# A change to a kernel

A Trainium2 kernel in Tile. Each change is traced through the code before it is run; then its result is given, and at the end why.

## The inputs

From the reference program:

~~~python
D_MODEL = 1024
BATCH = 1
SEQ = 1024
DEPTH = 1
D_MIX = D_MODEL
POOL_WINDOWS = (2, 4, 8, 16)
POOL_GROUPS = len(POOL_WINDOWS)
POOL_CH = 64
POOL_WIDTH = POOL_GROUPS * POOL_CH
MAX_WIN = max(POOL_WINDOWS)
HGRN_WIDTH = D_MIX - POOL_WIDTH
HGRN_HEAD_DIM = 128
HGRN_HEADS = HGRN_WIDTH // HGRN_HEAD_DIM
CHUNK = 64
D_FF = 4 * D_MODEL
RMS_EPS = 1e-5
IN_WIDTH = POOL_WIDTH + 4 * HGRN_WIDTH
kernel_name = "hymba_pool_hgrn2_hybrid"
_drawn_inputs = setup_inputs
def setup_inputs(seed: int = 0) -> dict:
    key = jax.random.key(seed)
    ks = jax.random.split(key, 12)
    f32 = jnp.float32
    x = jax.random.normal(ks[0], (BATCH, SEQ, D_MODEL), f32)
    norm_mix_g = 1.0 + 0.05 * jax.random.normal(ks[1], (DEPTH, D_MODEL), f32)
    w_in = jax.random.normal(ks[2], (DEPTH, D_MODEL, IN_WIDTH), f32) * D_MODEL ** -0.5
    pool_w = jax.random.normal(ks[3], (DEPTH, POOL_GROUPS, POOL_CH, POOL_CH), f32) * POOL_CH ** -0.5
    pool_scale = 1.0 + 0.1 * jax.random.normal(ks[4], (DEPTH, POOL_WIDTH), f32)
    hgrn_lb_logits = 0.5 * jax.random.normal(ks[5], (DEPTH, HGRN_WIDTH), f32)
    hgrn_norm_g = 1.0 + 0.05 * jax.random.normal(ks[6], (DEPTH, HGRN_WIDTH), f32)
    w_out = jax.random.normal(ks[7], (DEPTH, D_MIX, D_MODEL), f32) * D_MIX ** -0.5
    norm_mlp_g = 1.0 + 0.05 * jax.random.normal(ks[8], (DEPTH, D_MODEL), f32)
    w_up = jax.random.normal(ks[9], (DEPTH, D_MODEL, D_FF), f32) * D_MODEL ** -0.5
    w_down = jax.random.normal(ks[10], (DEPTH, D_FF, D_MODEL), f32) * D_FF ** -0.5
    final_norm_g = 1.0 + 0.05 * jax.random.normal(ks[11], (D_MODEL,), f32)
    return {"x": x, "norm_mix_g": norm_mix_g, "w_in": w_in, "pool_w": pool_w,
            "pool_scale": pool_scale, "hgrn_lb_logits": hgrn_lb_logits,
            "hgrn_norm_g": hgrn_norm_g, "w_out": w_out, "norm_mlp_g": norm_mlp_g,
            "w_up": w_up, "w_down": w_down, "final_norm_g": final_norm_g}
def setup_inputs(seed=0):
    import zlib
    import numpy as np
    out = dict(_drawn_inputs(seed))
    spreads = {}
    factors = {}
    for name, (base, spread) in spreads.items():
        noise = np.random.default_rng([zlib.crc32(name.encode()), seed]).standard_normal(out[name].shape)
        drawn = base * np.exp(spread * noise) if base else spread * noise
        out[name] = __import__('jax').numpy.asarray(drawn.astype(out[name].dtype))
    for name, factor in factors.items():
        out[name] = (out[name] * factor).astype(out[name].dtype)
    return out
~~~

## The kernel

This version passes the check below. Parts that the changes do not touch are left out, as marked.

~~~python
from contextlib import ExitStack
import numpy as np
import concourse.bass as bass
import concourse.tile as tile
from concourse import mybir
from concourse.masks import make_identity
from concourse._compat import with_exitstack
F32 = mybir.dt.float32
F32R = mybir.dt.float32r
BF16 = mybir.dt.bfloat16
U8 = mybir.dt.uint8
AF = mybir.ActivationFunctionType
ALU = mybir.AluOpType
P = 128
S = 1024
D = 1024
NT = S // P
KT = D // P
POOL_W = 256
HW = 768
NH = 6
D_FF = 4096
EPS = 1e-5
WINDOWS = (2, 4, 8, 16)
PAD = 16
FILL = 160
STAGES = ("near", "middle", "far", "keys", "updates", "output")
LAGS = {48: (5, 14, 8, 4, 1, 9), 64: (6, 19, 10, 0, 16, 10), 96: (6, 19, 10, 0, 18, 14)}
LAGS = {steps: dict(zip(STAGES, lags)) for steps, lags in LAGS.items()}
FIRST_LAG = 9
WARM_UP = 8
MIX_ORDER = (2, 3, 4, 5, 6, 0, 1, 7)
LEVELS = (1, 2, 4, 8, 16, 32)
TRIO = 3
FIRST_ORDER = (1, 2, 5, 6, 3, 7, 4)
ORDER = (1, 5, 6, 3, 7, 2, 4)
DOWN_ORDER = (1, 5, 3, 6, 7, 2, 4)
UP_GROUPS = D_FF // (4 * P)
DOWN_GROUPS = UP_GROUPS // 2
def storage_tile(chunk):
    return chunk // 2 + chunk % 2 * (NT // 2)
def storage_rows():
    order = np.empty((NT, P), np.int64)
    for c in range(NT):
        chunk = np.arange(c * P, (c + 1) * P)
        order[storage_tile(c)] = chunk[::-1] if c % 2 else chunk
    return order.reshape(S)
@with_exitstack
# ... lines 49 to 67 left out
):
    nc = tc.nc
    pe, act, dve, pool = nc.tensor, nc.scalar, nc.vector, nc.gpsimd
    const = ctx.enter_context(tc.tile_pool(name="const", bufs=1))
    small = ctx.enter_context(tc.tile_pool(name="small", bufs=4))
    filler = ctx.enter_context(tc.tile_pool(name="filler", bufs=1))
    filler.tile([P, FILL], U8, name="filler")
    big = ctx.enter_context(tc.tile_pool(name="big", bufs=4))
    psd = tc.alloc_tile_pool(name="psd", bufs=3, space=bass.MemoryType.PSUM)
    pss = tc.alloc_tile_pool(name="pss", bufs=2, space=bass.MemoryType.PSUM)
    psm = tc.alloc_tile_pool(name="psm", bufs=3, space=bass.MemoryType.PSUM)
    dram = ctx.enter_context(tc.tile_pool(name="dram", bufs=1, space=bass.MemoryType.DRAM))
    def spill(shape, name):
        return dram.tile(shape, F32, name=name, tag=name)
    def dense_ps(name):
        return psd.tile([P, 512], F32, tag="dense", name=name)
    def score_ps(name):
        return pss.tile([P, 512], F32, tag="score", name=name)
    def misc_ps(name):
        return psm.tile([P, 512], F32, tag="misc", name=name)
    ident = const.tile([P, P], F32, name="ident")
    make_identity(nc, ident)
    nhalf = const.tile([P, NT], F32, name="nhalf")
    pool.memset(nhalf, -0.5)
    junk = const.tile([P, 512], BF16, name="junk")
    def bcast_row(row, name):
        t = const.tile([P, D], F32, tag="gb", name=name)
        nc.sync.dma_start(t, row.partition_broadcast(P))
        return t
    def split(hi, lo, src):
        act.copy(hi, src)
        dve.tensor_tensor(out=lo, in0=src, in1=hi.bitcast(F32), op=ALU.subtract)
    def mm3(ps, lhs, rhs, start, stop, goes_on=False):
        (lh, ll), (rh, rl) = lhs, rhs
        pe.matmul(ps, lh, rh, start=start, stop=False, skip_group_check=goes_on)
        pe.matmul(ps, lh, rl, start=False, stop=False, skip_group_check=goes_on)
        pe.matmul(ps, ll, rh, start=False, stop=stop, skip_group_check=goes_on)
    def rstd_of(ss, n, width, small, name):
        ms = small.tile([P, n], F32, tag="ms", name=f"ms_{name}")
        dve.tensor_scalar(ms, ss, 1.0 / width, EPS, op0=ALU.mult, op1=ALU.add)
        r = small.tile([P, n], F32, tag="rstd", name=f"rstd_{name}")
        pool.tensor_tensor(out=r, in0=ms, in1=nhalf[:, :n], op=ALU.pow)
        return r
    def transposed(src, hi, lo, col, name):
        for b in range(2):
            pt = misc_ps(f"pt_{name}_{b}")
            for j in range(4):
                pe.transpose(pt[:, j * P:(j + 1) * P], src[:, (4 * b + j) * P:(4 * b + j + 1) * P], ident)
            pv = pt.rearrange("p (j t) -> p j t", j=4)
            split(hi[:, 4 * b:4 * b + 4, col:col + P], lo[:, 4 * b:4 * b + 4, col:col + P], pv)
    B = 32
    def blocks_turned(dst, src):
        dve.transpose(dst, src.rearrange("p n (b i) -> p b n i", i=B))
    def blocks_moved(dst, src, name):
        n = src.shape[2] * B
        t = spill([P, 4 * n], name)
        nc.sync.dma_start(t, src.rearrange("p b n i -> p (b n i)"))
        tv = t.rearrange("(a j) (b x) -> b j a x", a=4, b=4)
        for b in range(4):
            nc.sync.dma_start(dst[b * B:(b + 1) * B], tv[b])
    def big_pair(name):
        return [
            tuple(big.tile([P, KT, 512], F32R, tag="big", name=f"{name}_{part}{h}") for part in ("hi", "lo"))
            for h in range(2)
        ]
    wring = {"raw": [], "split": [], "n": 0}
    wring["split"] += [ctx.enter_context(tc.tile_pool(name="wsplit", bufs=4))]
    wraw = tc.alloc_tile_pool(name="wraw", bufs=2)
    wring["raw"] += [wraw]
    def load_w(src, shape, name, queue=nc.sync, raw=None, parts=split):
        n = wring["n"]
        wring["n"] += 1
        if raw is None:
            raw = wring["raw"][n % len(wring["raw"])].tile([P, *shape], F32, tag="raw", name=f"raw_{name}")
        queue.dma_start(raw, src)
        pool_ = wring["split"][n % len(wring["split"])]
        hi = pool_.tile([P, *shape], F32R, tag="whi", name=f"whi_{name}")
        lo = pool_.tile([P, *shape], F32R, tag="wlo", name=f"wlo_{name}")
        parts(hi, lo, raw)
        return hi, lo
    w_in_v = w_in[0].rearrange("(j p) c -> p j c", p=P)
    w_up_v = w_up[0].rearrange("(j p) c -> p j c", p=P)
    mixp = tc.alloc_tile_pool(name="mixp", bufs=2, side="right")
    def mix_tile(n, name):
        return mixp.tile([P, S], F32, tag="mix" if n < NH - 2 else "late", name=name, bufs=NH - 2 if n < NH - 2 else 2)
    mix = [None] * KT
    with ExitStack() as pa:
        cmix = pa.enter_context(tc.tile_pool(name="cmix", bufs=1))
        dmask = cmix.tile([P, 32], U8, name="dmask")
        lmask = cmix.tile([P, (len(LEVELS) - 1) * 2, 16], U8, name="lmask")
        ones = cmix.tile([P, 32], F32, name="ones")
        pconst = cmix.tile([P, 2, PAD + 1], F32, name="pconst")
        g1 = cmix.tile([P, KT], F32, name="g1")
        pscale = cmix.tile([P, 2], F32, name="pscale")
        hg = cmix.tile([P, NH], F32, name="hg")
        lbl = cmix.tile([P, NH], F32, name="lbl")
        lb = cmix.tile([P, NH], F32, name="lb")
        om = cmix.tile([P, NH], F32, name="om")
        pw = cmix.tile([P, 2, 64], F32, name="pw")
        pws = [cmix.tile([P, 2, P], F32R, name=f"pw_{part}") for part in ("hi", "lo")]
        ha = pa.enter_context(tc.tile_pool(name="ha", bufs=2))
        HALF = S // 2
        V0 = POOL_W + 2 * HW
        def strided(t, offset, dims):
            ap = t[:, :] if len(t.shape) == 2 else t.rearrange("p a b -> p (a b)")
            return bass.AP(ap.tensor, ap.offset + offset, [ap.ap[0], *[list(d) for d in dims]])
        def queries(t, m):
            return strided(t, m, [(HALF - m, 2), (2 * m, HALF // (2 * m)), (1, m)])
        def keys(t, m):
            return strided(t, 0, [(HALF + m, 2), (2 * m, HALF // (2 * m)), (1, m)])
        def sibling(t, of_keys, m):
            n = HALF // m
            off, step = (1, n - 1) if of_keys else (0, n + 1)
            return strided(t, off, [(step, 2), (2, n // 2), (0, m)])
        VC = TRIO * P
        def v_weights(trio):
            c0 = V0 + trio * VC
            return [load_w(w_in_v[:, 2 * b:2 * b + 2, c0:c0 + VC], [2, VC], f"v{trio}_{b}") for b in range(KT // 2)]
        warm = small.tile([P, 1], F32, tag="ss", name="warm")
# ... lines 187 to 192 left out
        def load_rows(i):
            t = mix_tile(i % NH, f"xn_{i}")
            nc.sync.dma_start(t, x[0, i * P:(i + 1) * P, :])
            return t
        scores = ha.tile([P, NT, P], F32, name="scores", tag="scores", bufs=1)
        within = ha.tile([P, NT, 32], F32, name="within", tag="within", bufs=1)
        hT = big_pair("hT")
        vts = {}
# ... lines 201 to 204 left out
        rms_col = const.tile([P, NT], F32, name="rms_col")
        rms_row = const.tile([P, S], F32, tag="gb", name="rms_row")
        def xt_hi(h, j):
            act.activation(hT[h][0][:, j, :], xts[h, j], AF.Copy, scale=g1[:, j:j + 1])
        def xt_lo(h, j):
            dve.scalar_tensor_tensor(
                out=hT[h][1][:, j, :], in0=xts[h, j], scalar=g1[:, j:j + 1], in1=hT[h][0][:, j, :].bitcast(F32),
                op0=ALU.mult, op1=ALU.subtract,
            )
        def load_xt(h, tags):
            for j in range(KT):
                if j % 2 == 0:
                    t = ha.tile([P, 2, HALF], F32, tag=tags[j // 2][0], name=f"xt_{h}_{j // 2}", bufs=tags[j // 2][1])
                nc.sync.dma_start(t[:, j % 2, :], x_t_v[:, j, h * HALF:(h + 1) * HALF])
                xts[h, j] = t[:, j % 2, :]
                yield j
        def first_V(h, ws, place):
            banks = [(score_ps if i == 3 else place)(f"ps_v0_{h}_{i}") for i in range(4)]
            for j in range(KT):
                (wh, wl), b = ws[j // 2], j % 2
                for parts in (((0, wh), (0, wl)), ((1, wh),)):
                    for i in range(4):
                        for part, w in parts:
                            pe.matmul(
                                banks[i][:, :VC], hT[h][part][:, j, i * P:(i + 1) * P], w[:, b, :],
                                start=j == 0 and part == 0 and w is wh, stop=j == KT - 1 and part == 1,
                            )
                yield
            return banks
        def row_scales(h, tiles):
            ss = small.tile([P, 4], F32, tag="sso", name=f"ssx_{h}")
            for i, t in enumerate(tiles):
                squares = ha.tile([P, D], BF16, tag="pair", name=f"squares_{h}_{i}", bufs=3)
                act.activation(squares, t, AF.Square, accum_out=ss[:, i:i + 1])
                yield
            ms = small.tile([P, 4], F32, tag="ms", name=f"msx_{h}")
# ... lines 241 to 243 left out
            rb = ha.tile([P, 4, P], F32, tag="pair", name=f"rb_{h}", bufs=3)
            dve.tensor_copy(rb, r[:, :, None].to_broadcast([P, 4, P]))
            yield
            pt = score_ps(f"pt_rms_{h}")
# ... lines 248 to 250 left out
        def finish(work):
            while True:
                try:
                    next(work)
                except StopIteration as end:
                    return end.value
        def values(trio):
            for hd in range(TRIO * trio, TRIO * (trio + 1)):
                vts[hd] = ha.tile([P, NT, P], F32, tag="V", name=f"V_{hd}", bufs=4)
# ... lines 260 to 273 left out
        def scaled_V(trio, ps, i):
            for n in range(TRIO):
                act.activation(
                    vts[TRIO * trio + n][:, i, :], ps[:, n * P:(n + 1) * P], AF.Copy, scale=rms_col[:, i:i + 1]
                )
        def col_tile(c0, name, raw=None, parts=split):
            return load_w(w_in_v[:, :, c0:c0 + P], [KT, P], name, raw=raw, parts=parts)
        def dense_T(dst, w, h, name):
            ps = dense_ps(f"ps_{name}_{h}")
            for j in range(KT):
                mm3(ps, (w[0][:, j, :], w[1][:, j, :]), (hT[h][0][:, j, :], hT[h][1][:, j, :]), j == 0, j == KT - 1)
                yield
            rv, pv = rms_row[:, h * HALF:(h + 1) * HALF], ps
            if len(dst.shape) == 3:
                rv, pv = rv.rearrange("p (c t) -> p c t", t=P), pv.rearrange("p (c t) -> p c t", t=P)
            dve.tensor_tensor(out=dst, in0=pv, in1=rv, op=ALU.mult)
            return ps
        def gated(t, w, h, name, weights=None):
            sl = t[:, h * HALF:(h + 1) * HALF]
            ps = yield from dense_T(sl, w, h, name)
            act.activation(ps, sl, AF.Sigmoid)
            if weights is None:
                dve.tensor_tensor(out=sl, in0=ps, in1=sl, op=ALU.mult)
            else:
                dve.scalar_tensor_tensor(out=sl, in0=ps, scalar=weights, in1=sl, op0=ALU.mult, op1=ALU.mult)
        def forget(f, k, w, h, hd):
            f, k = (t[:, h * HALF:(h + 1) * HALF] for t in (f, k))
            yield from dense_T(k, w, h, f"f{hd}")
            act.activation(f, k, AF.Sigmoid)
            act.activation(k, k, AF.Sigmoid, scale=-1.0)
            act.mul(k, k, om[:, hd:hd + 1])
            pool.tensor_scalar(f, f, om[:, hd:hd + 1], lb[:, hd:hd + 1], op0=ALU.mult, op1=ALU.add)
        def head_tiles(hd):
            return [ha.tile([P, S], F32, tag=tag, name=f"{tag}_{hd}", bufs=1 if tag == "F" else 2) for tag in "QFK"]
        def gate_input(hd):
            return ha.tile([P, S], F32, tag="G", name=f"g_{hd}", bufs=1)
        def q_weights(hd, raw=None, parts=split):
            return col_tile(POOL_W + hd * P, f"q_{hd}", raw, parts)
        def f_weights(hd, raw=None, parts=split):
            return col_tile(POOL_W + HW + hd * P, f"f{hd}", raw, parts)
        def early_raw(tag, name):
            return ha.tile([P, KT, P], F32, tag=tag, name=f"raw_{name}", bufs=1)
        def column_sums(ps, terms, cols):
            for g in range(4):
                pe.matmul(ps[g * 32:(g + 1) * 32, cols], ones, terms[:, :, g, :], start=True, stop=True)
        def hgrn(hd, q, f, k, vt):
            sc = scores
            d0 = ha.tile([P, S], F32, tag="pair", name=f"d0_{hd}", bufs=3)
            dve.tensor_tensor(out=d0, in0=q, in1=k, op=ALU.mult)
            dve.tensor_tensor(out=q, in0=q, in1=f, op=ALU.mult)
            d1 = ha.tile([P, HALF], F32, tag="pair", name=f"d1_{hd}", bufs=3)
# ... lines 325 to 327 left out
            dec = ha.tile([P, S], F32, tag="T", name=f"dec_{hd}", bufs=1)
            t_m, off = deepen(q, k, f, dec, 0, 1)
            def pairs_of(m):
                kq = ha.tile([P, 2, HALF], F32, tag="pair", name=f"kq_{hd}_{m}", bufs=3)
                ks, qs = kq[:, 0, :], kq[:, 1, :].rearrange("p (a j x) -> p a j x", a=2, x=P // 2)
                act.copy(qs.rearrange("p a j (n m) -> p a (j n) m", m=m), queries(q, m))
                act.copy(strided(ks, 0, [(m, 2), (2 * m, HALF // (2 * m)), (1, m)]), keys(k, m))
                return ks, qs
            def products_of(m, ks, qs, ps, off):
                w = max(32, 2 * m)
                for c in range(NT // 2):
                    for g in range(P // w):
                        pe.matmul(
                            strided(ps[g * w:(g + 1) * w], off + c * w // 2, [(2 * w, 2), (1, w // 2)]),
                            ks[:, c * P + g * w:c * P + (g + 1) * w], qs[:, :, c, g * w // 2:(g + 1) * w // 2],
                            start=True, stop=True,
                        )
            def take(m, ps, off):
                dve.copy_predicated(
                    strided(within, m, [(P - m, 2), (32, NT // 2), (2 * m, 16 // m), (1, m)]),
                    strided(lmask, 32 * LEVELS.index(m), [(16, 2), (0, NT // 2), (m, 16 // m), (1, m)]),
                    ps[:, off:off + 128].rearrange("p (a j n m) -> p a j n m", a=2, j=NT // 2, m=m),
                )
            ps = score_ps(f"sc_{hd}_near")
# ... lines 352 to 356 left out
            dve.copy_predicated(
                within, dmask[:, None, :].to_broadcast([P, NT, 32]), ps[:, :256].rearrange("p (c x) -> p c x", x=32)
            )
            take(1, ps, 256)
            take(2, ps, 384)
            kqs = []
            for m in (4, 8, 16):
                t_m, off = deepen(q, k, t_m, dec, off, m // 2)
                kqs.append(pairs_of(m))
            yield "middle"
            ps = score_ps(f"sc_{hd}_middle")
            for n, m in enumerate((4, 8, 16)):
# ... lines 369 to 371 left out
            for g in range(4):
                pr = slice(g * 32, (g + 1) * 32)
                act.copy(sc[pr, :, pr], within[pr])
            t_m, off = deepen(q, k, t_m, dec, off, 16)
            kq = pairs_of(32)
            t_m, off = deepen(q, k, t_m, dec, off, 32)
            yield "far"
            ps = score_ps(f"sc_{hd}_32")
            products_of(32, *kq, ps, 0)
# ... lines 381 to 390 left out
                pe.matmul(
                    ps[a:a + 64, i * 64:(i + 1) * 64], k[:, i * P + a:i * P + a + 64],
                    q[:, i * P + 64 - a:i * P + P - a], start=True, stop=True,
                )
            act.copy(sc[:64, :4, 64:], ps[:64, :256].rearrange("p (c t) -> p c t", c=4))
            act.copy(sc[64:, 4:, :64], ps[64:, 256:].rearrange("p (c t) -> p c t", c=4))
            t_m, off = deepen(q, k, t_m, dec, off, 64)
            kn = ha.tile([P, NT, P], F32, tag="Kn", name=f"kn_{hd}", bufs=1)
            st = ha.tile([P, NT, P], F32, tag="S", name=f"st_{hd}", bufs=1)
            yield "keys"
            by_blocks = hd in (TRIO - 1, TRIO)
            if by_blocks:
                turned = ha.tile([P, 4, NT - 1, B], F32, tag="pair", name=f"turned_k_{hd}", bufs=3)
                blocks_turned(turned, k[:, :(NT - 1) * P].rearrange("p (c t) -> p c t", t=P))
                kb = kn.rearrange("p c t -> p (c t)")[:, :(NT - 1) * P].rearrange("p (a x) -> p a x", a=4)
                blocks_moved(kb, turned, f"k_{hd}")
            for b in range(0 if by_blocks else 2):
                pt = misc_ps(f"ptk_{hd}_{b}")
                for c in range(4 - b):
# ... lines 410 to 414 left out
            for b in range(2):
                pu = misc_ps(f"pu_{hd}_{b}")
                for c in range(4 - b):
                    i = 4 * b + c
                    cs = slice(c * P, (c + 1) * P)
                    if not by_blocks:
                        pe.matmul(pu[:, cs], kn[:, i, :], vt[:, i, :], start=True, stop=True)
                        continue
# ... lines 423 to 425 left out
            for c in range(NT - 1):
                i, nxt = storage_tile(c), storage_tile(c + 1)
                u = pus[i // 4][:, (i % 4) * P:(i % 4 + 1) * P]
                if c == 0:
                    dve.tensor_copy(st[:, nxt, :], u)
                else:
                    dve.scalar_tensor_tensor(
                        out=st[:, nxt, :], in0=st[:, i, :], scalar=t_m[:, i:i + 1], in1=u, op0=ALU.mult, op1=ALU.add,
                    )
            yield "output"
            on = ha.tile([P, NT, P], F32, tag="Kn", name=f"on_{hd}", bufs=1)
            for b in range(2):
# ... lines 438 to 443 left out
                ss = small.tile([P, 4], F32, tag="sso", name=f"sso_{hd}_{b}")
                for c in range(4):
                    act.activation(junk[:, :P], po[:, c * P:(c + 1) * P], AF.Square, accum_out=ss[:, c:c + 1])
                r = rstd_of(ss, 4, P, small, f"o_{hd}_{b}")
                dve.tensor_tensor(
                    out=on[:, 4 * b:4 * b + 4, :], in0=po.rearrange("p (c t) -> p c t", c=4),
                    in1=r[:, :, None].to_broadcast([P, 4, P]), op=ALU.mult,
                )
            if hd == NH - 1:
                return on
            turned = ha.tile([P, 4, NT, B], F32, tag="S", name=f"turned_{hd}", bufs=1)
            blocks_turned(turned, on)
            ont = ha.tile([P, 4, NT * B], F32, tag="Kn", name=f"onT_{hd}", bufs=1)
            blocks_moved(ont, turned, f"on_{hd}")
            return ont
        def deepen(q, k, t_m, dec, off, m):
            n = S // (2 * m)
            dve.tensor_tensor(out=queries(q, m), in0=queries(q, m), in1=sibling(t_m, False, m), op=ALU.mult)
            dve.tensor_tensor(out=keys(k, m), in0=keys(k, m), in1=sibling(t_m, True, m), op=ALU.mult)
            tv = t_m.rearrange("p (n two) -> p n two", two=2)
            nxt = dec[:, off:off + n]
            dve.tensor_tensor(out=nxt, in0=tv[:, :, 0], in1=tv[:, :, 1], op=ALU.mult)
            return nxt, off + n
        def mixed(hd, on, gate, place=misc_ps):
            t = mix_tile(hd, f"mix_{2 + hd}")
            mix[2 + hd] = t
            if hd < NH - 1:
                by_quarter = "p (c a i) -> p a c i"
                dve.tensor_tensor(
                    out=t.rearrange(by_quarter, a=4, i=B), in0=on.rearrange("p a (c i) -> p a c i", i=B),
                    in1=gate.rearrange(by_quarter, a=4, i=B), op=ALU.mult,
                )
                return
            for b in range(2):
                pt = place(f"pto_{hd}_{b}")
                for c in range(4):
                    pe.transpose(pt[:, c * P:(c + 1) * P], on[:, 4 * b + c, :], ident)
                sl = slice(b * 512, (b + 1) * 512)
                dve.tensor_tensor(out=t[:, sl], in0=pt, in1=gate[:, sl], op=ALU.mult)
        def by_chunk(ap, h):
            v = ap.rearrange("p (c two t) -> p c two t", two=2, t=P)[:, :, h, :]
            return v[:, :, ::-1] if h else v
        def pool_input(kt, wins):
            u = ha.tile([P, S], F32, tag="GQ"[kt], name=f"u_{kt}", bufs=1 + kt)
            w = col_tile(kt * P, f"pool{kt}")
            ready_w["g"] = gate_weights(NH - 2 + kt)
            for h in range(2):
                yield from dense_T(by_chunk(u, h), w, h, f"pool{kt}")
# ... lines 492 to 506 left out
            parts = [wring["split"][0].tile([P, S], F32R, tag=f"w{part}", name=f"w{part}_win_{kt}") for part in ("hi", "lo")]
# ... lines 508 to 511 left out
        def pool_output(kt, u):
            t = ha.tile([P, S], F32, tag="V", name=f"mix_{kt}", bufs=4)
            for b in range(2):
                ps = score_ps(f"psp_{kt}_{b}")
                mm3(ps, [w[:, kt, :] for w in pws], [part[:, b * 512:(b + 1) * 512] for part in u], True, True)
                for h in range(2):
                    c0 = h * 512 + b * 256
                    act.mul(
                        t[:, c0:c0 + 256].rearrange("p (c t) -> p c t", t=P), by_chunk(ps, h), pscale[:, kt:kt + 1]
                    )
            mix[kt] = t
        def gate_weights(hd):
            return col_tile(POOL_W + 3 * HW + hd * P, f"g_{hd}")
        def gate(hd):
            gates[hd] = g = gate_input(hd)
            wg = ready_w.pop("g", None) or gate_weights(hd)
            for h in range(2):
                yield from gated(g, wg, h, f"g_{hd}", hg[:, hd:hd + 1])
        def beside(hd):
            if hd == TRIO:
                yield from gate(hd - 1)
            if hd + 1 < NH:
                heads[hd + 1] = q, f, k = head_tiles(hd + 1)
                wq = ready_w.pop("q", None) or q_weights(hd + 1)
                for h in range(2):
                    yield from gated(q, wq, h, f"q_{hd + 1}")
                wf = ready_w.pop("f", None) or f_weights(hd + 1)
                for h in range(2):
                    yield from forget(f, k, wf, h, hd + 1)
            if hd == TRIO - 1:
                yield from dense_V(1)
            elif hd + 2 < NH:
                yield from gate(hd)
            elif hd + 1 < NH:
                pooled[0] = yield from pool_input(0, [mix_tile(NH - 1, f"win{n}_0") for n in range(2)])
            else:
                wins = [ha.tile([P, S], F32, tag=tag, name=f"win{tag}_1", bufs=n) for tag, n in (("K", 2), ("F", 1))]
                yield from gate(hd - 1)
                pool_output(0, pooled[0])
                pooled[1] = yield from pool_input(1, wins)
                work = gate(hd)
                for _ in range(KT + KT // 2):
                    yield next(work)
                pool_output(1, pooled[1])
                yield from work
        heads, gates, pooled, ready_w, xts, w0 = {}, {}, {}, {}, {}, []
        def steps(work, n=KT):
            for _ in range(n):
                next(work)
        later = []
        def put_off(*split_of):
            later.append(split_of)
        with tc.manual_schedule(engines={mybir.EngineType.PE, mybir.EngineType.DVE, mybir.EngineType.Activation}):
            for j in load_xt(0, (("Q", 2), ("Q", 2), ("K", 2), ("K", 2))):
                xt_hi(0, j)
                if j % 2 == 0:
                    raw = wraw.tile([P, 2, VC], F32, tag="raw", name=f"raw_v0_{j // 2}")
                    w0.append([wring["split"][0].tile([P, 2, VC], F32R, tag=f"w{part}", name=f"w{part}_v0_{j // 2}") for part in ("hi", "lo")])
                n = 1 if j < 2 else 2 if j % 2 == 0 else 0
                if n:
                    ks = slice(j % 2, j % 2 + n)
# ... lines 573 to 586 left out
            mx = small.tile([P, NH], F32, tag="lbt", name="lb_shift")
            dve.tensor_tensor(out=mx, in0=lbl, in1=lbl, op=ALU.subtract)
            ex = small.tile([P, NH], F32, tag="lbt", name="lb_exp")
            act.activation(ex, mx, AF.Exp)
            rc = small.tile([P, NH], F32, tag="lbt", name="lb_rcp")
            dve.reciprocal(rc, ex)
            sm = small.tile([P, NH], F32, tag="lbt", name="lb_soft")
            dve.tensor_tensor(out=sm, in0=ex, in1=rc, op=ALU.mult)
            dve.tensor_tensor(out=lb, in0=sm, in1=sm, op=ALU.subtract)
            dve.tensor_scalar(om, lb, -1.0, 1.0, op0=ALU.mult, op1=ALU.add)
            heads[0] = q, f, k = head_tiles(0)
            values(0)
            scales = [row_scales(h, xns[4 * h:4 * h + 4]) for h in range(2)]
            steps(scales[0], 5)
            split(*later.pop(0))
            for i, ps in enumerate(vps):
                scaled_V(0, ps, i)
            vps = finish(first_V(1, w0, misc_ps))
            split(*later.pop(0))
            steps(scales[1], 5)
            finish(scales[0])
            for i, ps in enumerate(vps):
                scaled_V(0, ps, 4 + i)
            pool.memset(ones, 1.0)
            mraw = ha.tile([P, len(LEVELS) * 2 + 1, 32], mybir.dt.int32, tag="Kn", name="mraw", bufs=1)
# ... lines 612 to 626 left out
            for n in range(2):
                for e in range(2):
                    nc.sync.dma_start(pw[e * 64:(e + 1) * 64, n, :], pool_w[0, 2 * n + e])
            chain = hgrn(0, *heads[0], vts[0])
            stage = next(chain)
        for e in range(2):
            pr = slice(e * 64, (e + 1) * 64)
            split(*(w[pr, :, pr] for w in pws), pw[pr])
        with tc.manual_schedule(engines={mybir.EngineType.PE}):
            for hd in range(NH):
                work = beside(hd)
                lags = LAGS[{TRIO - 1: 96, TRIO: 64}.get(hd, 48)]
                if hd:
                    chain = hgrn(hd, *heads[hd], vts[hd])
                    stage = next(chain)
                while stage:
                    for _ in range(lags[stage] + (FIRST_LAG if hd == 0 and stage == "near" else 0)):
                        next(work, None)
                    if stage == "middle" and hd:
                        mixed(hd - 1, on, gates[hd - 1])
                    try:
                        stage = next(chain)
                    except StopIteration as end:
                        on, stage = end.value, None
                finish(work)
        def row_block(src, r0, n, c0, name):
            return load_w(src[r0 * P:(r0 + n) * P, c0:c0 + 512].rearrange("(j p) c -> p j c", p=P), [n, 512], name)
        ws = [None] * (KT // 2)
        mT = big_pair("mT")
        def mix_split(h, j):
            split(mT[h][0][:, j, :], mT[h][1][:, j, :], mix[j][:, h * 512:(h + 1) * 512])
        def first_operands(js):
            for j in js:
                if ws[j // 2] is None:
                    ws[j // 2] = row_block(w_out[0], j // 2 * 2, 2, 0, f"wo_0_{j // 2}")
                mix_split(0, j)
        for pool_ in (psm, pss, psd):
            pool_.release()
        psb = ctx.enter_context(tc.tile_pool(name="psb", bufs=8, space=bass.MemoryType.PSUM, reuse_waits="tile"))
        def bank(name):
            return psb.tile([P, 512], F32, tag="bank", name=name)
        def products_out(banks, weight, js):
            for j in js:
                for i, ps in banks.items():
                    m, c = mT[i // 4], i % 4 * P
                    mm3(ps, (m[0][:, j, c:c + P], m[1][:, j, c:c + P]), weight(j), j == MIX_ORDER[0], j == MIX_ORDER[-1])
        def left_weight(j):
            hi, lo = ws[j // 2]
            return hi[:, j % 2, :], lo[:, j % 2, :]
        with tc.manual_schedule(engines={mybir.EngineType.PE}):
# ... lines 677 to 679 left out
            with tc.manual_schedule(engines={mybir.EngineType.DVE, mybir.EngineType.Activation}):
                first_operands(MIX_ORDER[3:-1])
                mixed(NH - 1, on, gates[NH - 1], bank)
                first_operands(MIX_ORDER[-1:])
                products_out(first_rows, left_weight, MIX_ORDER[3:])
# ... lines 685 to 687 left out
    big2 = ctx.enter_context(tc.tile_pool(name="big2", bufs=3, side="right", reuse_waits="tile"))
    def pair_of(pool_, name):
        t = pool_.tile([P, 2, 4, 512], F32R, tag="big", name=name)
        return t[:, 0], t[:, 1]
    def sub(out_, a, b):
        dve.tensor_tensor(out=out_, in0=a, in1=b, op=ALU.subtract)
    def add(out_, a, b):
        dve.tensor_tensor(out=out_, in0=a, in1=b, op=ALU.add)
    ctx.enter_context(tc.manual_schedule(engines={mybir.EngineType.PE}))
    x_mid = [spill([P, D], f"x_mid{i}") for i in range(NT)]
    rawp = tc.alloc_tile_pool(name="rawp", bufs=2, reuse_waits="tile")
    sums = tc.alloc_tile_pool(name="sums", bufs=2, reuse_waits="tile")
    quadp = tc.alloc_tile_pool(name="quadp", bufs=4, reuse_waits="tile")
    with ExitStack() as pb:
        g2 = bcast_row(norm_mlp_g, "g2")
        xs = {}
        for n, (pool_, tag) in enumerate(((rawp, "raw"), (rawp, "raw"), (sums, "sum"), (sums, "sum"))):
            t = pool_.tile([P, 2, 512], F32, tag=tag, name=f"xl_{n}")
            xs[2 * n, 0], xs[2 * n + 1, 0] = t[:, 0], t[:, 1]
        wo1 = [pair_of(big2, f"wo_1_{b}") for b in range(2)]
        for b in range(2):
            raw = quadp.tile([P, 4, 512], F32, tag="quad", name=f"raw_wo_1_{b}")
# ... lines 710 to 715 left out
        def right_weight(j):
            hi, lo = wo1[j // 4]
            return hi[:, j % 4, :], lo[:, j % 4, :]
        def rstd_of_parts(parts, name):
            for n, ss in enumerate(parts):
                t = small.tile([P, 1], F32, tag="part", name=f"ms{n}_{name}", bufs=8)
                if n == 0:
                    dve.tensor_scalar(t, ss, 1.0 / D, EPS, op0=ALU.mult, op1=ALU.add)
                else:
                    dve.scalar_tensor_tensor(out=t, in0=ss, scalar=1.0 / D, in1=ms, op0=ALU.mult, op1=ALU.add)
                ms = t
            r = small.tile([P, 1], F32, tag="rstd", name=f"rstd_{name}")
            pool.tensor_tensor(out=r, in0=ms, in1=nhalf[:, :1], op=ALU.pow)
            return r
        quad = {k: quadp.tile([P, 4, 512], F32, tag="quad", name=f"quad_{k[0]}{k[1]}") for k in ((0, 1), (1, 0), (0, 0), (1, 1))}
        sss = [small.tile([P, 2], F32, tag="ss2", name=f"ss2_{i}", bufs=8) for i in range(NT)]
        def rows_out(i, dh, ps):
            xh, cs = xs[i, dh], slice(dh * 512, (dh + 1) * 512)
            add(xh, ps, xh)
            act.activation(junk, xh, AF.Square, accum_out=sss[i][:, dh:dh + 1])
            nc.gpsimd.dma_start(x_mid[i][:, cs], xh)
        def rows_normed(i):
            r = rstd_of_parts([sss[i][:, e:e + 1] for e in range(2)], f"n2_{i}")
            for dh in range(2):
                cs = slice(dh * 512, (dh + 1) * 512)
                dve.scalar_tensor_tensor(out=hns[i][:, cs], in0=xs[i, dh], scalar=r, in1=g2[:, cs], op0=ALU.mult, op1=ALU.mult)
        def mlp_input(i):
            for dh in range(2):
                pt = bank(f"pt_h2_{i}_{dh}")
                for j in range(4):
                    pe.transpose(pt[:, j * P:(j + 1) * P], hns[i][:, (4 * dh + j) * P:(4 * dh + j + 1) * P], ident)
                c = i % 4 * P
                act.copy(quad[dh, i // 4][:, :, c:c + P], pt.rearrange("p (j t) -> p j t", j=4))
        h2 = {}
        def operand(n, pool_, src):
            h2[n] = pair_of(pool_, f"h2op_{n}")
            split(*h2[n], src)
        def hi_part(hi, lo, src):
            act.copy(hi, src)
        def lo_part(hi, lo, src):
            dve.tensor_tensor(out=lo, in0=src, in1=hi.bitcast(F32), op=ALU.subtract)
        def mixed_blocks(i, between=lambda: None):
            b11, b12, b21, b22 = (quad[k][:, :, i % 4 * P:(i % 4 + 1) * P] for k in ((0, 0), (0, 1), (1, 0), (1, 1)))
            sub(b11, b12, b11)
            part = *(t[:, :, i % 4 * P:(i % 4 + 1) * P] for t in h2[5]), b11
            hi_part(*part)
            between()
            lo_part(*part)
            sub(b11, b22, b11)
            sub(b12, b22, b12)
            sub(b21, b21, b11)
        def product_out(i, dh):
            ps = bank(f"ps_o_{dh}_{i}")
            products_out({i: ps}, right_weight if dh else left_weight, MIX_ORDER)
            rows_out(i, dh, ps)
        for i, ps in first_rows.items():
            rows_out(i, 0, ps)
        for i in range(2, NT):
            product_out(i, 0)
        his = [wring["split"][0].tile([P, D], F32, tag="whi", name=f"hn_{n}") for n in range(2)]
        los = [wring["split"][0].tile([P, 2, 512], F32, tag="wlo", name=f"xr_{n}") for n in range(2)]
# ... lines 777 to 792 left out
        def up_raw(g, fh, dk, rawp):
            t = rawp.tile([P, 4, 256], F32, tag="raw", name=f"raw_wu_{g}_{fh}{dk}")
            c0 = (2 * g + fh) * 256
            nc.sync.dma_start(t, w_up_v[:, 4 * dk:4 * dk + 4, c0:c0 + 256])
            return t
        def up_sum(g, n, w, s):
            if n == 5:
                s[0] = sums.tile([P, 4, 256], F32, tag="sum", name=f"wsum_{g}")
                add(s[0], w[1, 0], w[1, 1])
            elif n == 6:
                sub(s[0], s[0], w[0, 0])
            elif n == 3:
                sub(s[0], w[0, 1], s[0])
            elif n == 7:
                s[1] = sums.tile([P, 4, 256], F32, tag="sum", name=f"wdif_{g}")
                sub(s[1], w[0, 0], w[1, 0])
            return {1: w[0, 0], 2: w[0, 1], 3: s.get(0), 4: w.get((1, 1)), 5: s.get(0), 6: s.get(0), 7: s.get(1)}[n]
        def up_split(g, n):
            pool_ = wring["split"][0]
            return tuple(pool_.tile([P, 4, 256], F32R, tag=f"w{part}", name=f"w{part}_wu_{g}_{n}") for part in ("hi", "lo"))
        def up_weights(g, n, w, s):
            src = up_sum(g, n, w, s)
            hi, lo = up_split(g, n)
            split(hi, lo, src)
            return hi, lo
        def up_product(n, weights, ps, fresh):
            hi, lo = weights
            for e in range(2):
                fc = slice(e * P, (e + 1) * P)
                for k in range(4):
                    mm3(
                        ps[e], (hi[:, k, fc], lo[:, k, fc]), (h2[n][0][:, k, :], h2[n][1][:, k, :]),
                        fresh and k == 0, k == 3, not fresh,
                    )
                yield e
        def up_banks(g, key):
            return [bank(f"ps_u{key}_{g}_{e}") for e in range(2)]
# ... lines 830 to 835 left out
        def first_operand(n):
            pool_, src = places_first[n]
            h2[n] = pair_of(pool_, f"h2op_{n}")
            return *h2[n], src
        def first_weights(n):
            src = up_sum(0, n, w_first, s_first)
            split_first[n] = up_split(0, n)
            return *split_first[n], src
# ... lines 844 to 846 left out
        for _ in up_product(1, split_first[1], first["a"], True):
# ... lines 848 to 859 left out
        for _ in up_product(2, split_first[2], first["b"], True):
            pass
        def up_group(g, order):
# ... lines 863 to 869 left out
            def quarter(name):
                place = {"h11": 0, "h22": 0, "h12": 1, "hs3": 1, "hs2": 2, "h21": 3, "hs4": 3}[name]
                if place not in pairs:
                    pairs[place] = [quadp.tile([P, 2, 2, 512], F32, tag="quad", name=f"hid_{g}_{place}"), 0]
                t, n = pairs[place]
                pairs[place][1] += 1
                return t[:, n]
            def relu2(t):
                dve.scalar_tensor_tensor(out=t, in0=t, scalar=0.0, in1=t, op0=ALU.max, op1=ALU.mult)
            def keep(n, t):
                nc.gpsimd.dma_start(store[n][:, at, :], t)
# ... lines 881 to 893 left out
            def drain(n):
                for e in range(2):
                    sums_out(n, e, banks[bank_of[n]][e])
            def run(n):
                key = bank_of[n]
                fresh = key not in banks
                if fresh:
                    banks[key] = up_banks(g, key)
                weights = ready[n] if n in ready else up_weights(g, n, w, s)
                return up_product(n, weights, banks[key], fresh)
# ... lines 904 to 955 left out
    with ExitStack() as pd:
        hraw = pd.enter_context(tc.tile_pool(name="hraw", bufs=3, reuse_waits="tile"))
        big3 = pd.enter_context(tc.tile_pool(name="big3", bufs=2, reuse_waits="tile"))
# ... lines 959 to 961 left out
        def squares(i, cs):
            ss = small.tile([P, 1], F32, tag="ss3", name=f"ss3_{i}_{cs.start}", bufs=16)
            act.activation(junk[:, :cs.stop - cs.start], xs[i][:, cs], AF.Square, accum_out=ss)
            return ss
        def right_half(i, y):
            ss = small.tile([P, 1], F32, tag="part", name=f"ss_{i}", bufs=8)
            dve.tensor_scalar(ss, squares(i, slice(512, D)), 1.0 / D, EPS, op0=ALU.mult, op1=ALU.add)
            sss[i] = ss
            ys[i] = y
            dve.tensor_tensor(out=y[:, 512:], in0=xs[i][:, 512:], in1=gf[:, 512:], op=ALU.mult)
        def row_scale(i, ss):
            ms = small.tile([P, 1], F32, tag="ms", name=f"ms_n3_{i}")
            dve.tensor_scalar(ms, ss, 1.0 / D, sss[i], op0=ALU.mult, op1=ALU.add)
            r = small.tile([P, 1], F32, tag="rstd", name=f"rstd_n3_{i}")
            pool.tensor_tensor(out=r, in0=ms, in1=nhalf[:, :1], op=ALU.pow)
            return r
        def left_rows(i, r):
            dve.scalar_tensor_tensor(out=ys[i][:, :512], in0=xs[i][:, :512], scalar=r, in1=gf[:, :512], op0=ALU.mult, op1=ALU.mult)
            nc.sync.dma_start(out[0, i * P:(i + 1) * P, :512], ys[i][:, :512])
        def last_rows(i, r):
            y, n = ys[i], 704
            dve.tensor_scalar(y[:, :n], y[:, :n], r, None, op0=ALU.mult)
            nc.sync.dma_start(out[0, i * P:(i + 1) * P, :n], y[:, :n])
            act.mul(y[:, n:], y[:, n:], r)
            act.dma_start(out[0, i * P:(i + 1) * P, n:], y[:, n:])
        def weighted(i, cs):
            dve.tensor_tensor(out=ys[i][:, cs], in0=xs[i][:, cs], in1=gf[:, cs], op=ALU.mult)
        def right_rows(i, r):
            act.mul(ys[i][:, 512:], ys[i][:, 512:], r)
            act.dma_start(out[0, i * P:(i + 1) * P, 512:], ys[i][:, 512:])
        def load_group(g):
            w, held = [], []
            for h in range(2):
                pool_ = big3 if g else places.pop(0)
                held.append(pool_)
                t = pool_.tile([P, 4, D], F32, tag="big", name=f"raw_wd_{g}_{h}")
                for e in range(2):
                    nc.sync.dma_start(t[:, 2 * e:2 * e + 2, :], w_down_v[:, 2 * g + e, h])
                w.append(t)
            return w, held
        def weights(w, n):
            w11, w12, w21, w22 = (t[:, :, s * 512:(s + 1) * 512] for t in w for s in range(2))
            if n == 5:
                sub(w11, w12, w11)
            elif n == 6:
                sub(w12, w22, w12)
                sub(w22, w22, w11)
            elif n == 4:
                sub(w21, w21, w22)
            return {1: w11, 2: w21, 3: w22, 4: w21, 5: w11, 6: w22, 7: w12}[n]
        def operands(g, n):
            if n == DOWN_ORDER[0]:
                groups[g] = load_group(g)
                if g == 0:
                    for i in range(NT):
                        xs[i] = wring["split"][0].tile([P, D], F32, tag=("whi", "wlo")[i % 2], name=f"x_{i}")
                        nc.sync.dma_start(xs[i], x_mid[i])
            raw = hraw.tile([P, 4, 512], F32, tag="hraw", name=f"hraw_{g}_{n}")
# ... lines 1020 to 1053 left out
        for at, (g, n) in enumerate(products[:-2]):
# ... lines 1055 to 1057 left out
            if last and n == 6:
                rows = [groups[g][0][0], places.pop(0).tile([P, 4, D], F32, tag="big", name="y")]
# ... lines 1060 to 1065 left out
        with tc.manual_schedule(engines={mybir.EngineType.DVE, mybir.EngineType.Activation, mybir.EngineType.Pool}):
# ... lines 1067 to 1069 left out
            for (g, n), (pools, a, b) in zip(products[-2:], ((pools, a, b), ahead)):
                for i, cs in product(g, n, a, b):
                    if cs.stop == 256:
# ... lines 1073 to 1075 left out
                        both = small.tile([P, 1], F32, tag="part", name=f"ss_{i}_left", bufs=8)
# ... lines 1077 to 1079 left out
                    if cs.start == 256:
                        ss = small.tile([P, 1], F32, tag="ss3", name=f"ss3_{i}_last", bufs=16)
# ... lines 1082 to 1095 left out
_INS = [
# ... lines 1097 to 1099 left out
_BY_COLUMN = ["norm_mix_g", "pool_scale", "hgrn_lb_logits", "hgrn_norm_g"]
_OUTS = [((1, S, D), "float32")]
# ... lines 1102 to 1115 left out
def kernel(**inputs):
# ... lines 1117 to 1129 left out
    for name, a in {**given, **_constants()}.items():
        arrays[f"in_{name}_dram"] = a
        args.append(nc.dram_tensor(f"in_{name}_dram", a.shape, _mybir.dt.from_np(a.dtype), kind="ExternalInput").ap())
    for i, (shape, dtype) in enumerate(_OUTS):
        dt = _mybir.dt.from_np(np.dtype(dtype))
        args.append(nc.dram_tensor(f"out_{i}_dram", shape, dt, kind="ExternalOutput").ap())
# ... lines 1136 to 1140 left out
~~~

## The check

Each version is built for the chip and then run in the instruction-level simulator with its race detector on. The run must end, and the outputs must be finite and agree with the reference within bounds. A version can fail by a data race, a semaphore race, a deadlock, NaN or inf, wrong values, a read of memory that it has not written, or a refusal by the build. The simulator fills memory that was never written with NaN and refuses most reads of bytes that still belong to an earlier tile. Tile gives a tile its slot at its first write; tiles of one tag take their slots in the order in which the code first writes them, while other ready work may be reordered; a deadlock over slots is found when the kernel is built.

## Change 1, to the kernel above

~~~diff
--- before.py
+++ after.py
@@ -25,8 +25,12 @@
 PAD = 16
 FILL = 160
 STAGES = ("near", "middle", "far", "keys", "updates", "output")
-LAGS = {48: (5, 14, 8, 4, 1, 9), 64: (6, 19, 10, 0, 16, 10), 96: (6, 19, 10, 0, 18, 14)}
-LAGS = {steps: dict(zip(STAGES, lags)) for steps, lags in LAGS.items()}
+LAGS = (
+    (5, 14, 8, 4, 1, 9), (0, 14, 8, 0, 16, 9), (0, 19, 10, 0, 18, 14), (0, 12, 10, 0, 20, 17), (0, 11, 8, 0, 16, 10),
+    (0, 11, 8, 4, 1, 9),
+)
+LAGS = [dict(zip(STAGES, lags)) for lags in LAGS]
+TURNED_KEYS = range(1, NH - 1)
 FIRST_LAG = 9
 WARM_UP = 8
 MIX_ORDER = (2, 3, 4, 5, 6, 0, 1, 7)
@@ -394,11 +398,12 @@
                 )
             act.copy(sc[:64, :4, 64:], ps[:64, :256].rearrange("p (c t) -> p c t", c=4))
             act.copy(sc[64:, 4:, :64], ps[64:, 256:].rearrange("p (c t) -> p c t", c=4))
-            t_m, off = deepen(q, k, t_m, dec, off, 64)
+            chunks = small.tile([P, NT], F32, tag="chunks", name=f"chunks_{hd}", bufs=2)
+            t_m, _ = deepen(q, k, t_m, chunks, 0, 64)
             kn = ha.tile([P, NT, P], F32, tag="Kn", name=f"kn_{hd}", bufs=1)
             st = ha.tile([P, NT, P], F32, tag="S", name=f"st_{hd}", bufs=1)
             yield "keys"
-            by_blocks = hd in (TRIO - 1, TRIO)
+            by_blocks = hd in TURNED_KEYS
             if by_blocks:
                 turned = ha.tile([P, 4, NT - 1, B], F32, tag="pair", name=f"turned_k_{hd}", bufs=3)
                 blocks_turned(turned, k[:, :(NT - 1) * P].rearrange("p (c t) -> p c t", t=P))
@@ -635,19 +640,21 @@
         with tc.manual_schedule(engines={mybir.EngineType.PE}):
             for hd in range(NH):
                 work = beside(hd)
-                lags = LAGS[{TRIO - 1: 96, TRIO: 64}.get(hd, 48)]
-                if hd:
-                    chain = hgrn(hd, *heads[hd], vts[hd])
-                    stage = next(chain)
+                lags, then = LAGS[hd], None
                 while stage:
                     for _ in range(lags[stage] + (FIRST_LAG if hd == 0 and stage == "near" else 0)):
                         next(work, None)
-                    if stage == "middle" and hd:
+                    if stage == "far" and hd:
                         mixed(hd - 1, on, gates[hd - 1])
+                    if stage == "output" and hd + 1 < NH:
+                        then = hgrn(hd + 1, *heads[hd + 1], vts[hd + 1])
+                        next(then)
                     try:
                         stage = next(chain)
                     except StopIteration as end:
                         on, stage = end.value, None
+                chain = then
+                stage = next(chain) if chain else None
                 finish(work)
         def row_block(src, r0, n, c0, name):
             return load_w(src[r0 * P:(r0 + n) * P, c0:c0 + 512].rearrange("(j p) c -> p j c", p=P), [n, 512], name)
~~~

### Trace

1. The diff, hunk by hunk.
 - `LAGS` becomes a tuple of six rows indexed by head. `TURNED_KEYS = range(1, NH - 1)` is heads 1 to 4.
 - The m=64 `deepen` writes `chunks` ([P, 8] F32, pool `small`, tag "chunks", bufs=2) instead of `dec` (tag "T", bufs=1).
 - `by_blocks` covers heads 1 to 4 instead of 2 and 3. It touches tag "pair", the "Kn" tile and DRAM spills `k_{hd}`.
 - In the driver, `hgrn(hd+1)` is created and advanced once before head hd's output segment, and once more before `finish(work)`. `mixed(hd-1)` moves from "middle" to "far".

2. Stage values. Would the extra `next(then)` lose a stage? The first `next` stops at the first yield, whose value is discarded. The second `next` sets `stage`. `STAGES` starts with "near" and the old loop keyed `FIRST_LAG` on it. The exact place of that yield is left out, but it precedes the printed `yield "middle"`. Heads 1 to 5 therefore enter the loop at "middle", and their near lag of 0 is never used. Head 0 still enters at "near" from the earlier `stage = next(chain)`. For head 5 `then` is None, so `stage` ends as None.

3. Are q, f, k of head hd+1 complete when `hgrn(hd+1, *heads[hd+1], ...)` is traced? `dense_T` yields 8 times, and its closing DVE operation needs the following `next`. Two halves of q and two of f take 32 yields, so 33 calls are needed.
 - hd=0: 14+14+8+4+1+9 = 50.
 - hd=1: 14+8+0+16+9 = 47.
 - hd=2: 19+10+0+18+14 = 61.
 - hd=3: `gate(2)` comes first, so 49 are needed; 12+10+0+20+17 = 59.
 - hd=4: 11+8+0+16+10 = 45.
 
 All suffice. `forget` ends with the ACT and Pool writes of k and f in that last call, so the readers are traced after every writer.

4. `vts[hd+1]` at hd=2 is `vts[3]`. `dense_V(1)` is left out. It starts at call 33, and 61 calls have run. `values(trio)` makes the tile objects; where it is called is not printed. The first segment and the near part read no `vt`. The first printed use is in "updates", after `finish(work)`. V tiles: `V_3` takes the fourth slot, and `V_4` and `V_5` follow heads 0 and 1, which are finished.

5. Does `mixed(hd-1, on, gates[hd-1])` see a complete gate at "far"?
 - hd=1, 2, 4: gates 0, 1, 3 were finished by `finish(work)` of the previous head.
 - hd=3: `gate(2)` runs first in `beside(3)` and needs 17 calls; 12+10 = 22.
 - hd=5: `gate(4)` needs 17; 11+8 = 19.
 
 `on` was set by the StopIteration of the previous chain and is not replaced before this head's chain ends.

6. Tag "G", bufs=1: could the next G writer be traced before the late `mixed`? At hd=1, `mixed(0)` comes after 22 calls and `gate(1)` starts at call 33. At hd=2 no G tile is made. At hd=3, `mixed(2)` is at 22 and `gate(3)` at 49. At hd=4, `mixed(3)` is at 19 and `u_0` follows q and f at call 33. At hd=5, `mixed(4)` is at 19, `u_1` uses Q, and `gate(5)` begins at 33. No G tile waits on a later reader.

7. Tag "Kn", bufs=1: order `kn_hd`, `on_hd`, `ont_hd`, then `kn_{hd+1}`. `mixed` now reads `ont` at "far". `kn_{hd+1}` is created by the `next(chain)` after that and first written after `yield "keys"`. The reader is therefore traced before the writer that needs the slot. Tag "S" similarly goes `turned_hd`, then `st_{hd+1}` in "updates". Both hold.

8. Tag "T", bufs=1: `dec_{hd+1}` may be written before head hd's output. Who still reads `dec_hd`? The state scan reads `t_m[:, i:i+1]`, now in `chunks`. The last printed reader of `dec_hd` is the m=64 `deepen`, through `sibling` and `tv`, both traced before "keys". Had the scan read `dec`, it would still precede `next(then)`, since the scan is above `yield "output"`.

9. The `chunks` operand. n = 1024/128 = 8, so `dec[:, off:off + n]` inside `deepen` is `chunks[:, 0:8]`, filled completely. The old `t_m` of 16 columns is still the source; the highest `sibling` index is 1+7+6 = 14. Scan indices run over `storage_tile(c)` for c=0..6, all below 8. It is an fp32 SBUF [P,1] scalar for VectorE, which the Trainium skill's VectorE page allows. Dropping the returned offset is harmless because no later printed `deepen` uses it.

10. Early start against shared tiles. `scores` is read by output of head hd; the next write is `act.copy(sc[pr, :, pr], within[pr])` after "middle", traced after that output. `within` is next written by near's `copy_predicated`, after its old reader in "middle". `F_{hd+1}` is read by the multiply of `q` by `f` and `deepen`; `F_{hd+2}` is written later in `beside(hd+1)`. `Q_{hd+2}` reuses `Q_hd`, whose last reader is the output segment, traced before `beside(hd+1)`. `K_hd` ends at "keys". In-place changes to head hd+1's q and k touch separate slots.

11. Tag "pair", bufs=3: could the order lock? The output segment makes no pair tile. `d0` and `d1` take slots of earlier kq or `turned_k` tiles, whose readers are already traced. Later kq tiles wait on near products earlier in PE order. `turned_k_1` and `turned_k_4` wait only for products finished before "keys". PSUM: the near bank may span the output if its yield stands after a matmul; the score tag has two slots and each output bank drains in sequence, so no cycle follows.

12. Transposed keys for heads 1 and 4. The source is 7 tiles of 128; spill [128, 896]; destination `kb` is a 3584-byte row inside the 4096-byte `kn`. Spill tags `k_1` to `k_4` are distinct and written before reading `tv`. Nothing in the path depends on the head. Lines 423 to 425 are left out, but the matmuls there are selected by the same flag.

13. Space at the mix phase, in bytes:
 - const 5696, small 1664, filler 160;
 - big 65536, wsplit 32768, wraw 8192, mixp 24576, cmix 3232;
 - ha 17·4096+1024 = 70656.
 
 The sum is 212480 against about 212,800. The new tag adds 2·32 = 64, giving 212544 and leaving about 300. Left-out allocations could change that, but the printed total fits.

14. Remaining work after the early near. At hd=1 one yield remains, at hd=4 three, at hd=2 about 35; they make values, gates or pool data read only later. At hd=5 the lags total 33, so `finish(work)` runs the rest, and pool windows use K and F slots whose readers are traced. PE keeps the traced order, and no near matmul needs data from that remainder.

15. Weighing. The riskiest access is `mixed(4)` reading `g_4`, with 19 calls against 17 needed; the lines `(0, 11, 8, 4, 1, 9)` and `if stage == "far" and hd` close it. The second is the single Kn slot, closed by `mixed` preceding `next(chain)`. The thin space margin is the main residual risk. The forecast is a pass.

Verdict before the run: it passes the check (chance of passing: 86 in 100).

### Result

The version passed the check. It also gave the right result on a Trainium2 chip.

## Why change 1 passed

A near version read memory that it had not written, or went out of bounds:

~~~text
RuntimeError: Attempt to read data for sbuf tensor g_2_2228 (id: 211) accessed memory that's potentially conflicting with
  - g_1_1394 (line 313, id: 145)
~~~

From that version to this one:

~~~diff
--- before.py
+++ after.py
@@ -645,5 +645,5 @@
                     for _ in range(lags[stage] + (FIRST_LAG if hd == 0 and stage == "near" else 0)):
                         next(work, None)
-                    if stage == "middle" and hd:
+                    if stage == "far" and hd:
                         mixed(hd - 1, on, gates[hd - 1])
                     if stage == "output" and hd + 1 < NH:
~~~

The weakest place is `mixed(hd - 1, on, gates[hd - 1])` at heads 3 and 5. There `beside(hd)` is itself still making the gate.

`gate(2)` has two halves of eight yields each. The ninth call writes the first half and the seventeenth writes the second. Head 3 now enters its loop at "middle", because its chain has already been advanced twice, by `next(then)` and by `stage = next(chain) if chain else None`. Only 12 calls precede that stage.

In the near version `mixed(2)` ran there and read all of `g_2`, whose second half was unwritten. Tag "G" has `bufs=1`, so those bytes still belonged to the previous gate. The message names `g_2_2228` against `g_1_1394`.

With `if stage == "far" and hd:` the count is 12+10 = 22, above 17. Head 5 has 11+8 = 19; at "middle" it would have 11, a second fault (not run).

In the kernel before the change, "middle" was safe: head 3 had made 6+19 = 25 calls and head 5 had made 5+14 = 19. The rule comes from the code's order of reads and writes. The message shows that the simulator refuses the stale read.

The trace in hindsight. The forecast was right. Step 5 decided it: 22 and 19 calls against 17, with step 6 closing the single G slot.

Step 9 is false: "the highest `sibling` index is 1+7+6 = 14". For queries the offset is 0 and the step n+1 = 9, giving 0+9+6 = 15, still inside the 16 columns.

Step 14's "about 35" for head 2 rests on the left-out `dense_V`. Step 2's place of the first yield, step 11's near bank and step 13's total also rest partly on left-out lines. The pass settles that space sufficed, that no slot cycle arose, and that the turned keys of heads 1 and 4 stay within bounds.

To carry over. When a software pipeline's early start removes a stage's lag, recount for each consumer how many generator calls precede it. Compare that with the call that writes the producer's last half, especially where the tile's tag has one slot.
